# A change to a kernel

A Trainium2 kernel in raw Bass. Each change is traced through the code before it is run; then its result is given, and at the end why.

## The inputs

From the reference program:

~~~python
D_MODEL = 1024
BATCH = 1
SEQ = 512
DEPTH = 2
HEAD_DIM = 64
FOX_HEADS = 8
NSA_HEADS = 8
NSA_KV_HEADS = 2
NSA_GROUP = NSA_HEADS // NSA_KV_HEADS
CMP_BLOCK = 32
CMP_STRIDE = 16
CMP_HIDDEN = 4 * HEAD_DIM
SEL_BLOCK = 64
SEL_TOPK = 16
WINDOW = 512
Q_BLOCK = 128
ROPE_THETA = 500000.0
ROPE_DIM = HEAD_DIM // 4
D_FF = 4 * D_MODEL
RMS_EPS = 1e-6
FORGET_BIAS_INIT = 3.0
FORCE_SCORE = 1e6
NEG_BIG = -1e30
FOX_W = FOX_HEADS * HEAD_DIM
NSA_W = NSA_HEADS * HEAD_DIM
KV_W = NSA_KV_HEADS * HEAD_DIM
SPLITS = (FOX_W, FOX_W, FOX_W, FOX_HEADS, NSA_W, 6 * KV_W, 3 * NSA_HEADS, D_MODEL, D_MODEL)
D_IN = sum(SPLITS)
GRID_W = 64
ROPE_THETA_2 = 10000.0
EPS = 1e-6
PLE_DIM = 256
MLA_HEADS = 8
MLA_Q_LORA = 256
MLA_KV_LORA = 128
MLA_NOPE = 64
MLA_ROPE = 32
MLA_V = 64
GLA_HEADS = 4
GLA_DK = 64
GLA_DV = 128
GLA_GATE_RANK = 16
GLA_GATE_NORM = 16.0
GLA_CHUNK = 64
GQA_HEADS = 16
GQA_KV_HEADS = 4
GQA_HEAD_DIM = 64
N_EXPERTS = 16
EC_CAPACITY_FACTOR = 2
EXPERT_FF = 1024
def setup_inputs(seed=0):
    out = dict(first_inputs(seed))
    for name, value in second_inputs(seed + 1).items():
        if name != "x":
            out[name + "_2"] = value
    return out
def setup_inputs(seed=0):
    import zlib
    import numpy as np
    out = dict(_drawn_inputs(seed))
    spreads = {}
    factors = {'norm_mix': 5.205,
     'b_forget': 3.276,
     'cmp_pos': 8.0,
     'cmp_b1': 8.0,
     'cmp_b2': 6.051,
     'norm_mlp': 3.282,
     'mla_q_norm_2': 8.0,
     'mla_kv_norm_2': 8.0,
     'gla_gate_b_fwd_2': 8.0,
     'gla_gate_w_bwd_2': 3.178,
     'gla_gate_b_bwd_2': 8.0,
     'gla_norm_2': 8.0,
     'gqa_q_norm_2': 8.0,
     'gqa_k_norm_2': 8.0,
     'ple_gate_b_2': 8.0}
    for name, (base, spread) in spreads.items():
        noise = np.random.default_rng([zlib.crc32(name.encode()), seed]).standard_normal(out[name].shape)
        drawn = base * np.exp(spread * noise) if base else spread * noise
        out[name] = __import__('jax').numpy.asarray(drawn.astype(out[name].dtype))
    for name, factor in factors.items():
        out[name] = (out[name] * factor).astype(out[name].dtype)
    return out
~~~

## The kernel

This version passes the check below. Parts that the changes do not touch are left out, as marked.

~~~python
from contextlib import ExitStack, contextmanager
import itertools
import numpy as np
import concourse.bass as bass
from concourse import mybir
F32 = mybir.dt.float32
F32R = mybir.dt.float32r
U32 = mybir.dt.uint32
ALU = mybir.AluOpType
ACT = mybir.ActivationFunctionType
AX = mybir.AxisListType
P = 128
T = 512
TT = T // P
D = 1024
DC = D // P
BANK = 512
NB = 8
# ... lines 19 to 38 left out
GC = 64
# ... lines 40 to 46 left out
class Chain:
    def __init__(self, eng, sem, base=0):
        self.eng, self.sem, self.n = eng, sem, base
    def step(self, ins):
        ins.then_inc(self.sem, 1)
        self.n = self.n + 1
        return ins
    def wait(self):
        self.eng.wait_ge(self.sem, self.n)
    def link(self, ins):
        self.step(ins)
        self.wait()
def runs_of(sems):
    runs = []
# ... lines 61 to 67 left out
def stage(nc, label, names, clear=()):
    with ExitStack() as ctx:
        sems = {n: ctx.enter_context(nc.semaphore(f"{label}_{n}_{next(SERIAL)}")) for n in names.split()}
        with nc.Block() as block:
            yield block, Names(**sems)
        for run in runs_of(list(sems.values()) + list(clear)):
            nc.sync.sem_clear(run)
        nc.all_engine_barrier(sem_only=True)
# ... lines 76 to 94 left out
    def prefetch(self, eng, tiles, n=RING):
# ... lines 96 to 100 left out
def out(rows, cols, mm, a=None, v=None, behind=0, run=None, bank=None, first=True, final=True, needs=None):
    return Names(rows=rows, cols=cols, mm=mm, a=a, v=v, behind=behind, run=run, bank=bank, first=first, final=final, needs=needs)
def tile(kc, n, load, outs, fence=False, raw=False):
    return Names(kc=kc, n=n, load=load, outs=outs, fence=fence, raw=raw)
def flips(C, src, dst, n=DC, loads=()):
    return Names(C=C, src=src, dst=dst, n=n, loads=list(loads), rms=None)
# ... lines 107 to 109 left out
    rows = norm_rows_of(ring)
    return Names(C=C, src=lambda i, j: rows[:, i, j * P:(j + 1) * P], dst=h, n=DC,
                 loads=[(gain, gain_dram.rearrange("(j p) -> p j", p=P))], rms=Names(gain=gain))
def beside(names, sp, pe, act, dve, pool, sp_after=()):
    return Names(names=names, sp=sp, pe=pe, act=act, dve=dve, pool=pool, sp_after=dict(sp_after))
def gemm(nc, label, ps, ring, tiles, pre=0, nxt=(), lead=None, also=(), side=None, banks=NB):
# ... lines 116 to 119 left out
    with ExitStack() as ctx:
# ... lines 121 to 133 left out
        last = [sum(len(os) for os in outs_of[:n + 1]) for n in range(len(tiles))]
# ... lines 135 to 141 left out
        parts = min(4, first)
# ... lines 143 to 149 left out
        bank = [k % banks if o.bank is None else o.bank for k, o in enumerate(outs)]
        before = [max((j for j in range(k) if bank[j] == bank[k] and (outs[j].a or outs[j].v)), default=None) for k in range(len(outs))]
        names = "out_done hi_done split evac_a evac_v chain_a chain_v loaded also flipped lead_hi lead_done"
        with stage(nc, label, f"{names} {side.names}" if side else names, clear=ready) as (block, s):
# ... lines 154 to 235 left out
            def _(act):
                chain = Chain(act, s.chain_a)
# ... lines 238 to 274 left out
            def _(dve):
                chain = Chain(dve, s.chain_v)
# ... lines 277 to 321 left out
    return out(rows, T, [m for j, k in enumerate(ks) for m in products(w[:, j, c0:c0 + rows], acts[:, k, :])], **evac)
def tm(w, acts, i, c0, cols, ks, **evac):
    return out(P, cols, [m for j, k in enumerate(ks) for m in products(acts[:, k, i * P:(i + 1) * P], w[:, j, c0:c0 + cols])], **evac)
def to(dst, eng, scale=1.0, func=ACT.Copy):
# ... lines 326 to 328 left out
def split_into(nc, label, jobs):
    with stage(nc, label, "hi_done done") as (block, s):
# ... lines 331 to 335 left out
        def _(dve):
            for n, (src, dst, scale) in enumerate(jobs):
                dve.wait_ge(s.hi_done, n + 1)
                if scale is None:
                    ins = dve.tensor_tensor(dst.lo, src, dst.hi.bitcast(F32), ALU.subtract)
                else:
                    ins = dve.scalar_tensor_tensor(dst.lo, src, scale, dst.hi.bitcast(F32), ALU.mult, ALU.subtract)
# ... lines 343 to 368 left out
def attention(nc, label, ps, C, groups, kind, oT, ring, nxt, cmp=None, scratch=None):
# ... lines 370 to 387 left out
    with ExitStack() as ctx:
# ... lines 389 to 402 left out
        with stage(nc, label, names) as (block, s):
# ... lines 404 to 416 left out
            def _(pe):
                def scores(u):
                    g, i = units[u]
                    n = keys(i)
                    if u >= 2:
                        pe.wait_ge(s.exped, 2 * (u - 1))
                    banks = [ps[:, S_BANK + 2 * (u % 2) + a, :] for a in range(2)]
                    more = []
                    for a in range(2):
                        if groups[g].bias:
                            more.append((a, *groups[g].bias(a, n), 0, n))
                    for a in range(2):
                        if kind == "causal":
                            more.append((a, C.ident_r[:, :], C.tri_neg[:, :], n - P, n))
                    for a in range(2):
                        q, k = groups[g].qk(a)
                        mm = pe.matmul(banks[a][:, 0:n], q[:, i * P:(i + 1) * P], k[:, 0:n], start=True, stop=not more)
                    if cmp and u == 0:
                        pe.wait_ge(s.sel_made, 1)
                    for j, (a, lhsT, rhs, lo, hi) in enumerate(more):
                        mm = pe.matmul(banks[a][:, lo:hi], lhsT, rhs, start=False, stop=(j >= len(more) - 2))
                    mm.then_inc(s.scored, 1)
# ... lines 439 to 449 left out
                def mix(g, kb):
                    opens = g == 0 or closes(g - 1)
                    if kb == 0:
                        landed(pe, TT * g + TT - 1)
                        if cmp and g == 0:
                            pe.wait_ge(s.c_copied, 2)
                        if opens and chunks_done[g] - closes(g) > 1:
                            pe.wait_ge(s.o_done, chunks_done[g] - closes(g) - 1)
                        if pieces[g]:
                            r = groups[g].cmp
                            for a in range(2):
                                mm = pe.matmul(ps[64 * a:64 * a + 64, bank_of(g), :], cmp.v[r, :], pcT[r, a, :], start=True, stop=False)
                            mm.then_inc(s.mixed, 1)
                    q0 = first_q(kb)
                    for a in range(2):
                        mm = pe.matmul(ps[64 * a:64 * a + 64, bank_of(g), q0:T], groups[g].v(a, kb), probsT[:, g % sets, a, kb, q0:T],
                                       start=(opens and kb == 0 and not pieces[g]), stop=(closes(g) and kb == TT - 1))
                    mm.then_inc(s.mixed, 1)
# ... lines 468 to 499 left out
            def _(act):
                def exponentials(u):
# ... lines 502 to 508 left out
                    for a in range(2):
                        act.activation(probs[:, u % (LAG + 1), a, 0:n], ps[:, S_BANK + 2 * (u % 2) + a, 0:n], ACT.Exp,
                                       bias=top[:, u % 8, a:a + 1], accum_out=total[:, u % 8, a:a + 1],
                                       scale=groups[g].sharp(i)[:, a:a + 1] if groups[g].sharp else 1.0).then_inc(s.exped, 1)
# ... lines 513 to 520 left out
                def keep(g):
                    if closes(g):
                        act.wait_ge(s.mixed, mixed_by[g])
                        act.activation(oT.hi[:, groups[g].chunk, :], ps[:, bank_of(g), :], ACT.Copy).then_inc(s.o_hi, 1)
# ... lines 525 to 555 left out
            def _(dve):
# ... lines 557 to 580 left out
                def keep(g):
                    if closes(g):
                        c = groups[g].chunk
                        dve.wait_ge(s.o_hi, chunks_done[g])
                        dve.tensor_tensor(oT.lo[:, c, :], ps[:, bank_of(g), :], oT.hi[:, c, :].bitcast(F32), ALU.subtract).then_inc(s.o_done, 1)
                v = pc[:, :, :, :, :].rearrange("p a i r n -> p (a i r) n") if cmp else None
                for step in range(nu + LAG + 2 + TT):
# ... lines 588 to 603 left out
                    if cmp and step == C_SCORES + 2:
# ... lines 605 to 610 left out
                        for a in range(2):
                            ins = dve.tensor_tensor(r[:, a], r[:, a], cmp.gate[:, a], ALU.mult)
# ... lines 613 to 620 left out
    act_chain.link(act.activation(t, t, ACT.Exp, scale=-1.0))
    act.activation(t, t, ACT.Ln, bias=1.0).then_inc(dve_ready, 1)
# ... lines 623 to 632 left out
def block1_layer(nc, ps, ring, C, x, I, l, pre, nxt):
    with ExitStack() as ctx:
# ... lines 635 to 640 left out
        with ExitStack() as c2:
# ... lines 642 to 688 left out
            with ExitStack() as c3:
# ... lines 690 to 692 left out
                groups = []
                for c in range(4):
                    groups.append(Names(chunk=c, qk=lambda a, c=c: (qa[rows(a), c, :], ka[rows(a), c, :]),
                                        v=lambda a, kb, c=c: va[:, kb, 128 * c + 64 * a:128 * c + 64 * a + 64],
                                        bias=lambda a, n, c=c: (sel[:, 2 * c + a, :], negc[:, 0:n]), gate=None, cmp=None, sharp=None))
                for c in range(4):
                    for b, kk in ((1, ksd), (2, kwd)):
                        groups.append(Names(chunk=4 + c, qk=lambda a, c=c, kk=kk: (qb[rows(a), c, :], kk[rows(a), c // 2, :]),
                                            v=lambda a, kb, c=c, b=b: vsw[:, kb, (b - 1) * 128 + c // 2 * 64:(b - 1) * 128 + c // 2 * 64 + 64],
                                            bias=None, gate=lambda a, i, c=c, b=b: g[:, i, 6 * c + 3 * a + b:6 * c + 3 * a + b + 1],
# ... lines 703 to 705 left out
                attention(nc, "at", ps, C, groups, "causal", h, ring, y_tiles, cmp, kvc)
        with ExitStack() as c2:
            mixed = pair(nc, c2, "mixed", [P, DC, T])
# ... lines 709 to 733 left out
        tiles = up_tiles[0] + down_tiles[0] + up_tiles[1] + down_tiles[1]
# ... lines 735 to 741 left out
def mix_tiles(I, l, sga, sgb):
# ... lines 743 to 745 left out
    def second(j):
        def v(e, p, st):
            mixed = mixed_of[0]
# ... lines 749 to 754 left out
    tiles = [tile(4, 512, lambda slot, name=name, c=c: [(slot, W(I[name][l], 4, 512 * c, 512))],
                  lambda w, m=m, c=c, evac=evac: [out(P, T, [q for k in range(4) for q in products(w[:, k, j * P:(j + 1) * P], oT_of[0][:, 4 * m + k, :])],
                                                      **evac(4 * c + j)) for j in range(4)])
             for c in range(2) for m, (name, evac) in enumerate((("w_o_fox", first), ("w_o_nsa", second)))]
    return tiles, mixed_of, oT_of
def residual_tiles(w, actT, chunks, add, row0=0, needs=None, pairwise=False):
    held, quarters = [], chunks // 4
    def piece(w, c, i, q, **more):
        return out(P, 512, [m for j in range(4) for m in products(actT[:, 4 * q + j, i * P:(i + 1) * P], w[:, j, :])],
                   bank=4 * c + i, first=(q == 0), needs=needs(q) if needs and c == 0 and i == 0 else None, **more)
# ... lines 765 to 784 left out
def rms_beside(C, ring, x, junk, front, back):
    rows, st = norm_rows_of(ring), C.norm_st
    SUMS, BIAS, STD = 0, 2, 3
    def square(c, i):
        def go(act, s):
            act.wait_ge(s.evac_v, s.done_v[(front if c == 0 else back) + i])
            act.activation(junk(c, i), x[:, i, 512 * c:512 * c + 512], ACT.Square, accum_out=st[:, SUMS + c, i:i + 1]).then_inc(s.n_squared, 1)
            if c == 1:
                act.wait_ge(s.n_squared, TT + i + 1)
                act.wait_ge(s.n_bias, 1)
                act.activation(st[:, STD, i:i + 1], st[:, SUMS + 1, i:i + 1], ACT.Sqrt, scale=1.0 / D, bias=st[:, BIAS, i:i + 1]).then_inc(s.n_std, 1)
# ... lines 796 to 799 left out
    def scale(*tokens):
        def go(dve, s):
            for i in tokens:
                dve.wait_ge(s.n_std, i + 1)
                dve.reciprocal(C.rstd[:, i:i + 1], st[:, STD, i:i + 1]).then_inc(s.n_rstd, 1)
# ... lines 805 to 809 left out
def first_rows(nc, C, x, ring, nxt):
    rows, st = norm_rows_of(ring), C.norm_st
    with stage(nc, "n0", "squared std rstd scaled") as (block, s):
# ... lines 813 to 816 left out
        def _(act):
            for i in range(TT):
                act.activation(rows[:, i, :], x[:, i, :], ACT.Square, accum_out=st[:, 0, i:i + 1]).then_inc(s.squared, 1)
                act.wait_ge(s.squared, i + 1)
                act.activation(st[:, 1, i:i + 1], st[:, 0, i:i + 1], ACT.Sqrt, scale=1.0 / D, bias=C.eps[:, :]).then_inc(s.std, 1)
        @block.vector
        def _(dve):
            for i in range(TT):
                dve.wait_ge(s.std, i + 1)
                dve.reciprocal(C.rstd[:, i:i + 1], st[:, 1, i:i + 1]).then_inc(s.rstd, 1)
                dve.wait_ge(s.rstd, i + 1)
                dve.tensor_scalar(rows[:, i, :], x[:, i, :], C.rstd[:, i:i + 1], None, ALU.mult).then_inc(s.scaled, 1)
def final_norm_beside(C, x, grow, gain_dram, at):
    def sp(sp, s):
        sp.dma_start(grow[:, :], gain_dram.rearrange("(a n) -> a n", a=1).broadcast_to([P, D])).then_inc(s.n_gain, 16)
    def scale(i):
# ... lines 833 to 837 left out
def layer_norm_beside(nc, ctx, C, x, gain_dram, bias_dram, label):
    FRONT, BACK = 4, 10
    rows = ctx.enter_context(sbuf(nc, f"{label}_rows", [P, 2, D], F32))
    stats = ctx.enter_context(sbuf(nc, f"{label}_stats", [P, TT, 2, 6], F32))
    st = ctx.enter_context(sbuf(nc, f"{label}_st", [P, TT, 4], F32))
    def sp(sp, s):
        for n, dram in enumerate((gain_dram, bias_dram)):
            sp.dma_start(rows[:, n, :], dram.rearrange("(a n) -> a n", a=1).broadcast_to([P, D])).then_inc(s.l_rows, 16)
# ... lines 846 to 854 left out
    def finish(dve, s, i):
# ... lines 856 to 860 left out
        dve.reciprocal(st[:, i, 3:4], st[:, i, 2:3]).then_inc(s.l_less, 1)
        dve.wait_ge(s.l_less, 2 * i + 2)
        dve.scalar_tensor_tensor(d, d, st[:, i, 3:4], rows[:, 1, :], ALU.mult, ALU.add).then_inc(s.l_done, 1)
    def row(i, both=True):
# ... lines 865 to 868 left out
    def deviation(i):
        def go(act, s):
            act.wait_ge(s.l_moments, i + 1)
            act.activation(st[:, i, 2:3], st[:, i, 1:2], ACT.Sqrt, bias=C.eps[:, :]).then_inc(s.l_std, 1)
# ... lines 873 to 875 left out
def compress_tables(nc, ctx, I, l, b1):
    def sb(name, shape):
        return ctx.enter_context(sbuf(nc, name, shape, F32))
    cols = sb("ccols", [P, 32])
# ... lines 880 to 882 left out
    rows = [(t.fb, I["b_forget"][l].rearrange("(h a) -> h a", a=1))]
# ... lines 884 to 911 left out
def prepare_beside(ps, C, I, fg, g, kvc, negc, rotated, sga, sgb, tail, small, small_loads):
# ... lines 913 to 928 left out
    def load_small(sp, s):
        for dst, src in loads:
            sp.dma_start(dst, src).then_inc(s.small_in, 16)
# ... lines 932 to 959 left out
    def pool(pool, s):
        pool.memset(tmp, 0.0).then_inc(s.r_zeroed, 1)
        pool.memset(ones, 1.0).then_inc(s.zeroed, 1)
        pool.memset(h_tm, 0.0).then_inc(s.zeroed, 1)
        pool.memset(negc[:, :].bitcast(F32), 0.0).then_inc(s.zeroed, 1)
        pool.memset(kcmp, 0.0).then_inc(s.zeroed, 1)
        pool.memset(vcmp, 0.0).then_inc(s.zeroed, 1)
# ... lines 967 to 977 left out
    def blocks_ready(pe, s):
        pe.wait_ge(s.blocks, 1)
        pe.wait_ge(s.small_in, 16 * len(loads))
    def gelu_ready(act, s):
        act.wait_ge(s.zeroed, 5)
# ... lines 983 to 1004 left out
    def forget(act, s):
        c = Chain(act, s.f_chain_a)
        act.wait_ge(s.small_in, 16 * len(loads))
# ... lines 1008 to 1015 left out
    def keep_keys(act, s):
        act.wait_ge(s.k_done, 1)
        act.wait_ge(s.zeroed, 5)
        act.activation(kcmp[:, :, 0:N_CMP], ps[:, K_BANK, 0:2 * N_CMP].rearrange("p (g n) -> p g n", g=2), ACT.Identity, bias=b2k).then_inc(s.k_kept, 1)
    def forget_done(act, s):
        act.wait_ge(s.f_done, 1)
    def make_blocks(dve, s):
        dve.wait_ge(s.small_in, 16 * len(loads))
        dve.wait_ge(s.evac_a, s.done_a[OUT_BLOCKS])
        dve.wait_ge(s.evac_v, s.done_v[OUT_BLOCKS])
        for a in range(2):
            for n in range(2):
                v = kvc[:, 2 * a + n, :].rearrange("p (m t two) -> p t m two", t=8, two=2)
                for half in range(2):
                    ins = dve.tensor_tensor(blk[:, a, 8 * half:8 * half + 8, n * N_CMP:(n + 1) * N_CMP], v[:, :, half:half + N_CMP, 0],
                                            pos[:, a, 8 * half:8 * half + 8].unsqueeze(2).broadcast_to([P, 8, N_CMP]), ALU.add)
        ins.then_inc(s.blocks, 1)
    def sum_logs(dve, s):
# ... lines 1034 to 1039 left out
        dve.wait_ge(s.zeroed, 5)
# ... lines 1041 to 1043 left out
    def keep_values(dve, s):
        dve.wait_ge(s.v_done, 1)
        dve.wait_ge(s.zeroed, 5)
        for n in range(4):
            ins = dve.tensor_tensor(vcmp[32 * n:32 * n + N_CMP, :], ps[0:N_CMP, V_BANK, n // 2 * HD:(n // 2 + 1) * HD], b2v[0:N_CMP, :], ALU.add)
# ... lines 1049 to 1063 left out
def sums_norm(nc, label, ps, C, jobs, add, back, ring=None, nxt=()):
    n_jobs, m = len(jobs), back.shape[0]
    with ExitStack() as ctx:
# ... lines 1067 to 1069 left out
        with stage(nc, label, "squared ones_ready summed std inverse split spread scaled") as (block, s):
# ... lines 1071 to 1075 left out
            def _(act):
                for n, (x, _) in enumerate(jobs):
                    if n >= 4:
                        act.wait_ge(s.summed, n - 3)
                    act.activation(sq[:, n % 4, :], x, ACT.Square).then_inc(s.squared, 1)
                act.activation(back_r[:, :, :], back, ACT.Copy).then_inc(s.ones_ready, 1)
                act.wait_ge(s.summed, n_jobs)
                act.activation(r[:, 0, :], ps[0:m, 0, :], ACT.Sqrt, bias=C.eps[0:m, :]).then_inc(s.std, 1)
            @block.vector
            def _(dve):
                dve.wait_ge(s.std, 1)
                dve.reciprocal(r[:, 1, :], r[:, 0, :]).then_inc(s.inverse, 1)
                dve.wait_ge(s.inverse, 1)
                dve.tensor_copy(rs.hi[:, :], r[:, 1, :]).then_inc(s.inverse, 1)
                dve.wait_ge(s.inverse, 2)
                dve.tensor_tensor(rs.lo[:, :], r[:, 1, :], rs.hi[:, :].bitcast(F32), ALU.subtract).then_inc(s.split, 1)
                for n, (x, gain) in enumerate(jobs):
                    dve.wait_ge(s.spread, n + 1)
                    dve.scalar_tensor_tensor(x, x, gain, ps[:, 1 + n % 7, :], ALU.mult, ALU.mult).then_inc(s.scaled, 1)
            @block.tensor
            def _(pe):
# ... lines 1097 to 1101 left out
                for n in range(n_jobs):
                    if n >= 7:
                        pe.wait_ge(s.scaled, n - 6)
                    pe.matmul(ps[:, 1 + n % 7, :], back_r[:, n, :], rs.hi[:, :], start=True, stop=False)
                    pe.matmul(ps[:, 1 + n % 7, :], back_r[:, n, :], rs.lo[:, :], start=False, stop=True).then_inc(s.spread, 1)
def even_beside(nc, ctx, ps, C, I, x, ring, n_split, cq, ckv, cs, gq, gk, lr, og, gains, add, back):
# ... lines 1108 to 1114 left out
    tot, dec = sb("tot", [P, 2, 2, T // GC]), sb("dec", [P, 2, 2, T // GC])
# ... lines 1116 to 1124 left out
    squares = [first_ex[:, 0, :], first_ex[:, 1, :], spare[:, 3, :]]
# ... lines 1126 to 1130 left out
    qg = [la[:, 0:2, :], gq]
    kg = [la[:, 2:4, :], gk]
    def sp(sp, s):
        sp.dma_start(grow[:, :], I["norm_final"].rearrange("(a n) -> a n", a=1).broadcast_to([P, D])).then_inc(s.n_gain, 16)
# ... lines 1135 to 1142 left out
    def square_queries(act, s):
# ... lines 1144 to 1146 left out
        act.activation(squares[0], chunks[0], ACT.Square).then_inc(s.e_squared, 1)
        act.wait_ge(s.evac_v, s.done_v[1])
        act.activation(squares[1], chunks[1], ACT.Square).then_inc(s.e_squared, 1)
    def square_keys(act, s):
        act.wait_ge(s.evac_a, s.done_a[2])
        act.activation(squares[2], chunks[2], ACT.Square).then_inc(s.e_squared, 1)
    def gate(act, s, c, d):
        act.wait_ge(s.e_z, at(c, d) + 1)
        act.activation(la[:, at(c, d), :], ps[:, SUM_BANK + (at(c, d) + 1) % 4, :], ACT.Identity, bias=gb[:, d, c:c + 1]).then_inc(s.e_gate, 1)
    def sums_and_gates(pe, s):
        pe.wait_ge(s.e_tables, landed)
        for n in range(3):
            pe.wait_ge(s.e_squared, n + 1)
            pe.matmul(ps[0:2, SUM_BANK, :], add[:, n, :], squares[n], start=(n == 0), stop=(n == 2)).then_inc(s.e_summed, 1)
# ... lines 1161 to 1166 left out
    def roots_and_gates(act, s):
        act.wait_ge(s.e_summed, 3)
        act.activation(roots[:, 0, :], ps[0:2, SUM_BANK, :], ACT.Sqrt, bias=C.eps[0:2, :]).then_inc(s.e_std, 1)
        for n in range(3):
            gate(act, s, n // 2, n % 2)
    def sigmoids(act, s):
# ... lines 1173 to 1176 left out
        act.activation(spare[:, :, :], spare[:, :, :], ACT.Exp, scale=-1.0).then_inc(s.e_log, 1)
        act.wait_ge(s.e_log, 2)
        for n in range(4):
            act.activation(spare[:, n, :], spare[:, n, :], ACT.Ln, bias=1.0).then_inc(s.e_log, 1)
    def inverses(dve, s):
        dve.wait_ge(s.e_std, 1)
        dve.reciprocal(roots[:, 1, :], roots[:, 0, :]).then_inc(s.e_inverse, 1)
# ... lines 1184 to 1194 left out
    def scale(dve, s):
        for n, chunk in enumerate(chunks):
            dve.wait_ge(s.e_spread, n + 1)
            dve.scalar_tensor_tensor(chunk, chunk, gains[:, n:n + 1], ps[:, SPREAD_BANK + n, :], ALU.mult, ALU.mult).then_inc(s.e_scaled, 1)
    def round_chunks(act, s):
        act.wait_ge(s.e_scaled, 3)
        for n, chunk in enumerate(chunks):
            act.activation(cs.hi[:, n, :], chunk, ACT.Copy).then_inc(s.e_hi, 1)
    def rest_of_chunks(dve, s):
        for n, chunk in enumerate(chunks):
            dve.wait_ge(s.e_hi, n + 1)
            dve.tensor_tensor(cs.lo[:, n, :], chunk, cs.hi[:, n, :].bitcast(F32), ALU.subtract).then_inc(s.e_lo, 1)
    def logs(dve, s):
        ch = Chain(dve, s.e_chain)
        for n in range(4):
            dve.wait_ge(s.e_log, 3 + n)
            ch.link(dve.scalar_tensor_tensor(la[:, n, :], la[:, n, :], 0.0, spare[:, n, :], ALU.min, ALU.subtract))
            ch.link(dve.tensor_scalar(la[:, n, :], la[:, n, :], 1.0 / 16.0, None, ALU.mult))
    def scans(dve, s):
        ch = Chain(dve, s.e_chain, 8)
        for n in range(4):
            ch.step(dve.tensor_tensor_scan(cum[:, n, :], reset[:, :], la[:, n, :], 0.0, ALU.mult, ALU.add))
    def totals(dve, s):
        ch = Chain(dve, s.e_chain, 12)
        ch.wait()
        ch.link(dve.tensor_copy(tot[:, :, :, :].rearrange("p c d n -> p (c d) n"), cum[:, :, GC - 1::GC]))
        for c in range(2):
            ch.link(dve.tensor_tensor(la[:, at(c, 1), :], la[:, at(c, 1), :], cum[:, at(c, 1), :], ALU.subtract))
            v = "p (n m) -> p n m"
            ch.link(dve.tensor_tensor(cum[:, at(c, 1), :].rearrange(v, m=GC), la[:, at(c, 1), :].rearrange(v, m=GC),
                                      tot[:, c, 1, :].unsqueeze(2).broadcast_to([P, T // GC, GC]), ALU.add))
    def left_over(dve, s):
        for n, (c, d) in enumerate(jobs):
            v3 = "p (n m) -> p n m"
            dve.tensor_tensor(spare[:, n, :].rearrange(v3, m=GC), tot[:, c, d, :].unsqueeze(2).broadcast_to([P, T // GC, GC]),
                              cum[:, at(c, d), :].rearrange(v3, m=GC), ALU.subtract).then_inc(s.e_left, 1)
    def decays(act, s):
        act.wait_ge(s.e_left, 1)
        act.activation(dec[:, :, :, :], tot[:, :, :, :], ACT.Exp).then_inc(s.e_dec, 1)
    def exponentials(*ns):
        def go(act, s):
            if ns[0] == 0:
                decays(act, s)
            for n in ns:
# ... lines 1239 to 1246 left out
                act.activation(ex[n % 2][:, 1, :], cum[:, at(c, d), :], ACT.Exp, scale=-1.0).then_inc(s.e_exped, 1)
                act.activation(spare[:, n, :], spare[:, n, :], ACT.Exp).then_inc(s.e_exped, 1)
        return go
    def mix(*ns):
        def go(dve, s):
            for n in ns:
                c, d = jobs[n]
                dve.wait_ge(s.e_exped, 3 * n + 3)
                if n == 0:
                    dve.wait_ge(s.evac_a, s.done_a[6])
                    dve.wait_ge(s.evac_v, s.done_v[7])
                dve.tensor_tensor(spare[:, n, :], gk[:, c, :], spare[:, n, :], ALU.mult)
                dve.tensor_tensor(qg[d][:, c, :], gq[:, c, :], ex[n % 2][:, 0, :], ALU.mult)
                dve.tensor_tensor(kg[d][:, c, :], gk[:, c, :], ex[n % 2][:, 1, :], ALU.mult).then_inc(s.e_mixed, 1)
        return go
# ... lines 1262 to 1272 left out
            act.activation(cum[:, at(*jobs[n]), :], ps[:, FLIP_BANK + n, :], ACT.Copy).then_inc(s.e_kept, 1)
        return go
    def keep_v(n):
        def go(dve, s):
            dve.wait_ge(s.e_flipped, n + 1)
            dve.tensor_copy(cum[:, at(*jobs[n]), :], ps[:, FLIP_BANK + n, :])
        return go
    def then(*parts):
        def go(eng, s):
            for part in parts:
                part(eng, s)
        return go
    def pool(pool, s):
        for n in range(LAST - RING + 1, LAST + 1):
            pool.wait_ge(s.split, n_split(n))
            pool.memset(ring.slots[:, n % RING, :], 0.0)
    names = ("n_gain n_x e_tables e_ones e_squared e_summed e_std e_inverse e_split e_spread e_scaled e_hi e_lo e_z e_gate e_log e_chain e_left "
             "e_dec e_exped e_mixed e_flipped e_kept")
    side = beside(names, sp,
                  {5: sums_and_gates, 7: last_gate, 8: spread, 21: flip(0, 1), 23: flip(2, 3)},
                  {3: square_queries, 4: square_keys, 6: roots_and_gates, 7: sigmoids, 10: round_chunks, 15: exponentials(0, 1), 17: exponentials(2, 3),
                   22: keep_a(0), 24: keep_a(2)},
                  {2: final_norm(0), 3: final_norm(1), 4: final_norm(2), 5: final_norm(3), 7: inverses, 9: scale, 10: logs, 11: scans,
                   13: totals, 14: then(rest_of_chunks, left_over), 16: mix(0), 17: mix(1), 19: mix(2), 20: mix(3),
                   22: keep_v(1), 24: keep_v(3)},
                  pool, {3: load_tables})
    side.update(qg=qg, kg=kg, kut=cum[:, :, :].rearrange("p (c d) t -> p c d t", c=2), dec=dec)
    return side
def gla(nc, ps, ring, C, I, G, v, r, og, nxt):
    nch = T // GC
    with ExitStack() as ctx:
        def sb(name, shape, dt=F32):
            return ctx.enter_context(sbuf(nc, name, shape, dt))
        qg, kg, kut, dec = G.qg, G.kg, G.kut, G.dec
        st = ring.slots[:, :, :].rearrange("p (a b) (n e) -> p a b n e", a=2, n=nch)
# ... lines 1308 to 1322 stand in the diff
            def _(pool):
# ... lines 1324 to 1409 stand in the diff
    return [tile(DC, 256, lambda slot: [(slot, W(w_in, DC, E["cq"], 256))], None),
            tile(DC, 192, lambda slot: [(slot[:, :, 0:160], W(w_in, DC, E["ckv"], 160)), (slot[:, :, 160:192], W(w_in, DC, E["lr"], 32))], None)]
def mla_tiles(w_uq, w_ukv, cs, late):
    sc = 96 ** -0.5
    def two_heads(dst, c, eng):
        def a(e, p, st):
            e.activation(dst[0:HD, 2 * c, :], p[0:HD], ACT.Copy)
            return e.activation(dst[0:HD, 2 * c + 1, :], p[HD:P], ACT.Copy)
        def v(e, p, st):
            e.tensor_copy(dst[0:HD, 2 * c, :], p[0:HD])
            return e.tensor_copy(dst[0:HD, 2 * c + 1, :], p[HD:P])
        return dict(a=a) if eng == "A" else dict(v=v)
    def scaled_heads(dst, c):
        def a(e, p, st):
            e.activation(dst[0:HD, 2 * c, :], p[0:HD], ACT.Copy, scale=sc)
            return e.activation(dst[0:HD, 2 * c + 1, :], p[HD:P], ACT.Copy, scale=sc)
        return dict(a=a)
    def by_part(w, kc, order):
        def load(slot):
            moves = []
            for k in range(kc):
                src, c = w[k * P:(k + 1) * P, :].rearrange("p (h e) -> p h e", h=8), 0
                for a, b in order:
                    moves.append((slot[:, k, c:c + 8 * (b - a)].rearrange("p (h e) -> p h e", h=8), src[:, :, a:b]))
                    c += 8 * (b - a)
            return moves
        return load
    def queries(w):
        qh, _, _, turned = late
        return ([fm(w, cs, P * g, P, range(2), **to(turned[:, g, :], "AV"[g], sc)) for g in range(2)]
                + [fm(w, cs, 256 + P * c, P, range(2), **scaled_heads(qh, c)) for c in range(4)])
    def keys_and_values(w):
        _, kh, vm, _ = late
        return ([fm(w, cs[:, 2:3, :], P * c, P, range(1), **two_heads(kh, c, "AV"[c % 2])) for c in range(4)]
                + [out(P, 512, products(cs[:, 2, i * P:(i + 1) * P], w[:, 0, 512:1024]), **to(vm[:, i, :], "VA"[i % 2])) for i in range(TT)])
# ... lines 1445 to 1447 left out
def ropes_beside(nc, ctx, ps, qh, kh, kx, turned, perm, cos, sin):
    tmp = ctx.enter_context(sbuf(nc, "turn_tmp", [P, 3, T], F32))
    rope_rows = slice(HD, 96)
# ... lines 1451 to 1466 left out
    def turn_queries(g):
        def go(dve, s):
# ... lines 1469 to 1472 left out
            for a in range(4):
                rows = slice(32 * a, 32 * a + 32)
# ... lines 1475 to 1484 left out
def even_mixer(nc, outer, ps, ring, C, I, x, mixT, og, nxt):
    w_in, w_uq, w_ukv = I["w_in_even_2"][0], I["w_uq_2"][0], I["w_ukv_2"][0]
    E = EVEN
    with ExitStack() as ctx:
# ... lines 1489 to 1493 left out
        with ExitStack() as c2:
# ... lines 1495 to 1499 left out
            with ExitStack() as c3:
                h = pair(nc, c3, "xT_e", [P, DC, T])
                def tokens(c0, dst):
                    return tile(DC, 256, lambda slot: [(slot, W(w_in, DC, c0, 256))],
                                lambda w: [tm(w, h, i, 0, 256, range(DC), **to(dst[:, i, :], "AV"[i % 2])) for i in range(TT)])
                def features(c0, dst, scale=1.0):
                    return tile(DC, 256, lambda slot: [(slot, W(w_in, DC, c0, 256))],
                                lambda w: [fm(w, h, 128 * j, P, range(DC), **to(dst[:, j, :], "AV"[j], scale)) for j in range(2)])
                tiles = [
                    features(E["cq"], cq),
                    tile(DC, 192, even_tiles(I)[1].load,
                         lambda w: [fm(w, h, 0, P, range(DC), **to(ckv[:, 0, :], "A")),
# ... lines 1512 to 1528 left out
        groups = [Names(chunk=c, qk=lambda a, c=c: (qh[:, 2 * c + a, :], kh[:, 2 * c + a, :]),
                        v=lambda a, kb, c=c: vm[:, kb, HD * (2 * c + a):HD * (2 * c + a) + HD], bias=None, gate=None, cmp=None, sharp=None) for c in range(4)]
        attention(nc, "mla", ps, C, groups, "full", mixT, ring, nxt)
# ... lines 1532 to 1534 left out
def odd_mixer(nc, ps, ring, C, I, x, mixT, nxt):
    w_in = I["w_in_odd_2"][0]
    with ExitStack() as ctx:
# ... lines 1538 to 1562 left out
        groups = [Names(chunk=c, qk=lambda a, c=c: (q[rows(a), c, :], k[rows(a), c // 2, :]),
# ... lines 1564 to 1567 left out
def heads_beside(nc, ctx, ps, C, I, q, k, rq):
# ... lines 1569 to 1572 left out
    before = [sum(x.shape[1] for x, _ in turning[:n]) for n in range(len(turning) + 1)]
# ... lines 1574 to 1578 left out
    gn = [I[n][0].rearrange("(d a) -> d a", a=1) for n in ("gqa_q_norm_2", "gqa_k_norm_2")]
# ... lines 1580 to 1612 left out
    def square_keys(act, s):
# ... lines 1614 to 1617 left out
        for m in range(4):
            act.activation(sq[:, m, :], k[:, m, :], ACT.Square).then_inc(s.n_squared, 1)
# ... lines 1620 to 1644 left out
    def root_keys(act, s):
        act.wait_ge(s.n_summed, 1)
        act.activation(rk[:, :, :], k_sums, ACT.Sqrt, scale=1.0 / HD, bias=C.eps[:, :]).then_inc(s.n_std, 1)
    def root_queries(g):
        def go(act, s):
            act.wait_ge(s.n_summed, g + 2)
            act.activation(rq[:, :, 4 * g:4 * g + 4], q_sums[g % 2][:, :, 4 * g:4 * g + 4], ACT.Sqrt, bias=ones[:, 2:3]).then_inc(s.n_std, 1)
        return go
    def invert_keys(dve, s):
        dve.wait_ge(s.n_std, 1)
        dve.reciprocal(rk[:, :, :], rk[:, :, :]).then_inc(s.n_inverse, 1)
    def invert_queries(g):
        def go(dve, s):
            dve.wait_ge(s.n_std, g + 2)
            dve.reciprocal(rq[:, :, 4 * g:4 * g + 4], rq[:, :, 4 * g:4 * g + 4]).then_inc(s.n_inverse, 1)
# ... lines 1660 to 1720 left out
def route_beside(nc, ctx, ps, C, x, xT, pt, pT, pb, I, iota, pos, aff_s, xs, E, i):
# ... lines 1722 to 1813 left out
    def softmax(dve, s):
# ... lines 1815 to 1820 left out
        dve.tensor_tensor(lg[:, :, :], lg[:, :, :], mx[:, 0, :].unsqueeze(2).broadcast_to(tri), ALU.subtract).then_inc(s.less_max, 1)
# ... lines 1822 to 1824 left out
        dve.tensor_tensor(aff[:, :, :], lg[:, :, :], mx[:, 2, :].unsqueeze(2).broadcast_to(tri), ALU.mult).then_inc(s.aff_done, 1)
# ... lines 1826 to 1880 left out
def experts(nc, ps, ring, C, w1, w3, w2, x, xs, iota, pos, aff_s, E, i, gain, bias, store=None, nxt=()):
    order = (w1, w3, w2)
    quarters = D // 256
    pairs, turns, W2_PAIR = quarters * len(order), NE // 2, 2 * quarters
    per = 2 * pairs
# ... lines 1886 to 1888 left out
    with ExitStack() as ctx:
# ... lines 1890 to 1896 left out
        rows, y, st = sb("ln2_rows", [P, 2, D]), sb("ln2_y", [P, TT, D]), sb("ln2_st", [P, 5, TT])
# ... lines 1898 to 1915 left out
        def last(it):
            return isinstance(it, int) and it == turns - 1
        names = "tiles_done pos_staged aff_staged selected sel_flipped selT_done weighed g_done gathered xe_done silu hid_done flipped hidT_done ye_hi ye_done scattered added n_rows n_sum n_mean n_squares n_std n_rstd n_less n_done stored"
        with stage(nc, f"ex{i}", names, clear=ready) as (block, s):
# ... lines 1920 to 1922 left out
            def _(sp):
# ... lines 1924 to 1936 left out
                for n, dram in enumerate((gain, bias)):
                    sp.dma_start(rows[:, n, :], dram.rearrange("(a n) -> a n", a=1).broadcast_to([P, D])).then_inc(s.n_rows, 16)
# ... lines 1939 to 1963 left out
            def _(pe):
# ... lines 1965 to 1988 left out
                def turn(it):
                    for m in range(pairs):
# ... lines 1991 to 1993 left out
                        if m == W2_PAIR:
                            if not last(it):
                                pe.wait_ge(s.selected, it + 1)
                                pe.wait_ge(s.silu, it + 1)
# ... lines 1998 to 2041 left out
            def _(act):
# ... lines 2043 to 2046 left out
                def turn(it):
# ... lines 2048 to 2050 left out
                    act.activation(gate[:, :, :], ps[:, H1_BANK:H1_BANK + 2, :], ACT.Silu).then_inc(s.silu, 1)
# ... lines 2052 to 2059 left out
                    act.activation(ye.hi[:, :], ps[:, Y_BANK:Y_BANK + 2, :].rearrange("p b n -> p (b n)"), ACT.Copy,
                                   scale=g_now[:, :]).then_inc(s.ye_hi, 1)
# ... lines 2062 to 2066 left out
                for t in range(TT):
# ... lines 2068 to 2070 left out
                    act.activation(junk[:, t, :], x[:, t, :], ACT.Square, bias=col(LESS_MEAN, t), accum_out=col(SQUARES, t)).then_inc(s.n_squares, 1)
                    act.wait_ge(s.n_squares, t + 1)
                    act.activation(col(STD, t), col(SQUARES, t), ACT.Sqrt, scale=1.0 / D, bias=C.eps[:, :]).then_inc(s.n_std, 1)
            @block.vector
            def _(dve):
# ... lines 2076 to 2078 left out
                def add(count, n, bank=None):
                    dve.wait_ge(s.scattered, count)
                    d = x[:, n // 2, 512 * (n % 2):512 * (n % 2) + 512]
                    dve.tensor_tensor(d, d, ps[:, TR_BANK + n % 2 if bank is None else bank, :], ALU.add).then_inc(s.added, 1)
                def turn(it):
# ... lines 2084 to 2093 left out
                    dve.wait_ge(s.silu, it + 1)
# ... lines 2095 to 2127 left out
def ple_tiles(I, i, xT, pT, pb, C, x, pg):
    def gate(w, n, t):
        cols = slice(256 * n, 256 * n + 256)
# ... lines 2131 to 2133 left out
    def embed(w, hf, t):
        cols = slice(512 * hf, 512 * hf + 512)
# ... lines 2136 to 2140 left out
        return out(P, 512, [m for k in range(2) for m in products(pT[0][:, k, t * P:(t + 1) * P], w[:, k, cols])], v=v)
# ... lines 2142 to 2179 left out
def build(nc, I, result, sizes=None):
# ... lines 2181 to 2183 left out
        ps = ctx.enter_context(nc.psum_tensor("ps", [P, NB, BANK], F32))
        ring = Ring(nc, ctx)
        x = sb("x", [P, TT, D])
        columns = sb("columns", [P, 32])
        C = Names(ident=sb("ident", [P, P]), ones=sb("ones", [P, P]), cmp_row=columns[:, 0:1], eps=columns[:, 1:2], rstd=columns[:, 4:8],
                  norm_st=columns[:, 8:24].rearrange("p (a t) -> p a t", a=4),
                  **{n: ctx.enter_context(sbuf(nc, n, shape, F32R)) for n, shape in
                     (("ident_r", [P, P]), ("tri_neg", [P, P]), ("cmp_neg", [P, TT, 32]))})
# ... lines 2192 to 2231 left out
    for n, rot, rows, starts, size in ((2, 32, list(range(16)) * 8, (0, 32, 64, 96), P), (3, 64, list(range(32)) * 4, (0, 64), P)):
        ax = rot // 2
        base = np.float32(10000.0) ** (-np.arange(0, ax, 2, dtype=np.float32) / np.float32(ax))
        row, col = np.arange(T) // 64, np.arange(T) % 64
# ... lines 2236 to 2244 left out
        add = np.zeros((P, len(row_of), m), np.float32)
# ... lines 2246 to 2266 left out
~~~

## The check

Each version is built for the chip and then run in the instruction-level simulator with its race detector on. The run must end, and the outputs must be finite and agree with the reference within bounds. A version can fail by a data race, a semaphore race, a deadlock, NaN or inf, wrong values, a read of memory that it has not written, or a refusal by the build. The simulator fills memory that was never written with NaN and refuses most reads of bytes that still belong to an earlier tile.

## Change 1, to the kernel above

~~~diff
--- before.py
+++ after.py
@@ -1308,15 +1308,22 @@
         att = sb("att", [P, 2, 2, 2 * P])
         mask = sb("gmask", [P, 2, 2, 2 * P])
         gn, sg, sm = sb("gnorm", [P, P]), sb("gsq", [P, TT, 512]), sb("gsm", [P, 3, TT, 4])
-        with stage(nc, "gs", "small_in zeroed grown updated scored masked out_done squares reduced std chain silu chain_p") as (block, s):
-            order = [[(n, n + 1) for n in range(nch - 1)], [(n, n - 1) for n in range(nch - 1, 0, -1)]]
+        S_BANK_G, O_BANK_G = 3, 4
+        groups = [(i, d) for i in range(TT) for d in range(2)]
+        order = [[(n, n + 1) for n in range(nch - 1)], [(n, n - 1) for n in range(nch - 1, 0, -1)]]
+        updates = [(step, d, c) for step in range(nch - 1) for d in range(2) for c in range(2)]
+        def grown_at(m):
+            return ps[:, m % 6 // 2, 256 * (m % 2):256 * (m % 2) + 256]
+        def group_behind(m):
+            return m // 3 if m % 3 == 2 and m // 3 < len(groups) else None
+        with stage(nc, "gs", "small_in zeroed grown updated scored masked mixed out_done squares reduced std inverse scaled silu") as (block, s):
             @block.sync
             def _(sp):
                 with nc.allow_non_contiguous_dma("small tables"):
-                    sp.dma_start(gn[:, :], I["gla_norm_2"][0].rearrange("(a n) -> a n", a=1).broadcast_to([P, P])).then_inc(s.small_in, 16)
                     for d in range(2):
                         for h in range(4):
                             sp.dma_start(mask[:, d, h % 2, h // 2 * P:(h // 2 + 1) * P], I["c_gmask"][d]).then_inc(s.small_in, 16)
+                    sp.dma_start(gn[:, :], I["gla_norm_2"][0].rearrange("(a n) -> a n", a=1).broadcast_to([P, P])).then_inc(s.small_in, 16)
                 sp.wait_ge(s.out_done, TT)
                 ring.prefetch(sp, nxt)
             @block.gpsimd
@@ -1324,86 +1331,90 @@
                 pool.memset(att[:, :, :, :], 0.0).then_inc(s.zeroed, 1)
             @block.tensor
             def _(pe):
-                m = 0
-                for step in range(nch - 1):
-                    for d in range(2):
-                        n, _ = order[d][step]
+                def scores(g):
+                    i, d = groups[g]
+                    if g:
+                        pe.wait_ge(s.masked, g)
+                    for h in range(4):
+                        rows = slice(64 * (h % 2), 64 * (h % 2) + 64)
+                        mm = pe.matmul(ps[:, S_BANK_G, 256 * (h % 2) + h // 2 * P:256 * (h % 2) + (h // 2 + 1) * P],
+                                       kg[d][rows, h // 2, i * P:(i + 1) * P], qg[d][rows, h // 2, i * P:(i + 1) * P], start=True, stop=True)
+                    mm.then_inc(s.scored, 1)
+                def mix(g):
+                    i, d = groups[g]
+                    pe.wait_ge(s.masked, g + 1)
+                    for h in range(4):
+                        mm = pe.matmul(ps[:, O_BANK_G + i, h * P:(h + 1) * P], att[:, d, h % 2, h // 2 * P:(h // 2 + 1) * P],
+                                       v[:, i, h * P:(h + 1) * P], start=(h == 0 and d == 0), stop=False, skip_group_check=True)
+                    mm.then_inc(s.mixed, 1)
+                def states(i):
+                    parts = [(n, c, d) for n in (2 * i, 2 * i + 1) for c in range(2) for d in range(2) if (d, n) not in ((0, 0), (1, nch - 1))]
+                    for n, c, d in parts:
                         b = (n % 2) * GC
-                        for c in range(2):
-                            if m >= NB:
-                                pe.wait_ge(s.updated, m - NB + 1)
-                            pe.matmul(ps[:, m % NB, 0:256], kut[b:b + GC, c, d, n // 2 * P:(n // 2 + 1) * P],
-                                      v[b:b + GC, n // 2, c * 256:(c + 1) * 256], start=True, stop=True).then_inc(s.grown, 1)
-                            m += 1
-                pe.wait_ge(s.updated, m)
-                def scores(i):
-                    for d in range(2):
-                        if i > 0:
-                            pe.wait_ge(s.masked, 2 * (i - 1) + d + 1)
-                        for h in range(4):
-                            rows = slice(64 * (h % 2), 64 * (h % 2) + 64)
-                            mm = pe.matmul(ps[:, 2 * d + h % 2, h // 2 * P:(h // 2 + 1) * P], kg[d][rows, h // 2, i * P:(i + 1) * P],
-                                           qg[d][rows, h // 2, i * P:(i + 1) * P], start=True, stop=True)
-                        mm.then_inc(s.scored, 1)
+                        mm = pe.matmul(ps[b:b + GC, O_BANK_G + i, c * 256:(c + 1) * 256], qg[d][:, c, n * GC:(n + 1) * GC],
+                                       st[:, d, c, n, :], start=False, stop=((n, c, d) == parts[-1]), skip_group_check=True)
+                    mm.then_inc(s.out_done, 1)
+                for m, (step, d, c) in enumerate(updates):
+                    n, _ = order[d][step]
+                    b = (n % 2) * GC
+                    if m >= 6:
+                        pe.wait_ge(s.updated, m - 5)
+                    pe.matmul(grown_at(m), kut[b:b + GC, c, d, n // 2 * P:(n // 2 + 1) * P],
+                              v[b:b + GC, n // 2, c * 256:(c + 1) * 256], start=True, stop=True).then_inc(s.grown, 1)
+                    g = group_behind(m)
+                    if g is not None:
+                        scores(g)
+                        if g:
+                            mix(g - 1)
+                mix(len(groups) - 1)
+                pe.wait_ge(s.updated, len(updates))
                 for i in range(TT):
-                    scores(i)
-                    pe.wait_ge(s.masked, 2 * i + 2)
-                    o = ps[:, 4 + i, :]
-                    for h in range(4):
-                        for d in range(2):
-                            pe.matmul(o[:, h * P:(h + 1) * P], att[:, d, h % 2, h // 2 * P:(h // 2 + 1) * P], v[:, i, h * P:(h + 1) * P],
-                                      start=(h == 0 and d == 0), stop=False, skip_group_check=True)
-                    for n in (2 * i, 2 * i + 1):
-                        b = (n % 2) * GC
-                        for c in range(2):
-                            for d in range(2):
-                                mm = pe.matmul(o[b:b + GC, c * 256:(c + 1) * 256], qg[d][:, c, n * GC:(n + 1) * GC],
-                                               st[:, d, c, n, :], start=False, stop=(n % 2 == 1 and c == 1 and d == 1), skip_group_check=True)
-                    mm.then_inc(s.out_done, 1)
+                    states(i)
             @block.scalar
             def _(act):
                 act.activation(r[:, :, :], r[:, :, :], ACT.Silu).then_inc(s.silu, 1)
                 for i in range(TT):
                     act.wait_ge(s.out_done, i + 1)
-                    act.activation(sg[:, i, :], ps[:, 4 + i, :], ACT.Square).then_inc(s.squares, 1)
-                act.wait_ge(s.reduced, 1)
-                act.activation(sm[:, 1, :, :], sm[:, 0, :, :], ACT.Sqrt, scale=1.0 / 128, bias=C.eps[:, :]).then_inc(s.std, 1)
+                    act.activation(sg[:, i, :], ps[:, O_BANK_G + i, :], ACT.Square).then_inc(s.squares, 1)
+                    act.wait_ge(s.reduced, i + 1)
+                    act.activation(sm[:, 1, i, :], sm[:, 0, i, :], ACT.Sqrt, scale=1.0 / 128, bias=C.eps[:, :]).then_inc(s.std, 1)
             @block.vector
             def _(dve):
-                ch = Chain(dve, s.chain)
-                m = 0
-                for step in range(nch - 1):
-                    for d in range(2):
-                        n, to = order[d][step]
-                        for c in range(2):
-                            dve.wait_ge(s.grown, m + 1)
-                            if step:
-                                dve.wait_ge(s.updated, m - 3)
-                            for a in range(2):
-                                rows, cols = slice(64 * a, 64 * a + 64), slice(128 * a, 128 * a + 128)
-                                last = dve.scalar_tensor_tensor(st[rows, d, c, to, cols], st[rows, d, c, n, cols],
-                                                                dec[rows, c, d, n:n + 1], ps[rows, m % NB, cols], ALU.mult, ALU.add)
-                            last.then_inc(s.updated, 1)
-                            m += 1
-                dve.wait_ge(s.zeroed, 1)
-                dve.wait_ge(s.small_in, 16 * 9)
+                def keep(g):
+                    i, d = groups[g]
+                    if g == 0:
+                        dve.wait_ge(s.zeroed, 1)
+                        dve.wait_ge(s.small_in, 16 * 9)
+                    dve.wait_ge(s.scored, g + 1)
+                    if g >= 2:
+                        dve.wait_ge(s.mixed, g - 1)
+                    dve.copy_predicated(att[:, d, :, :], mask[:, d, :, :].bitcast(U32),
+                                        ps[:, S_BANK_G, :].rearrange("p (a n) -> p a n", a=2)).then_inc(s.masked, 1)
+                for m, (step, d, c) in enumerate(updates):
+                    n, to = order[d][step]
+                    dve.wait_ge(s.grown, m + 1)
+                    if step:
+                        dve.wait_ge(s.updated, m - 3)
+                    for a in range(2):
+                        rows, cols = slice(64 * a, 64 * a + 64), slice(128 * a, 128 * a + 128)
+                        last = dve.scalar_tensor_tensor(st[rows, d, c, to, cols], st[rows, d, c, n, cols],
+                                                        dec[rows, c, d, n:n + 1], grown_at(m)[rows, cols], ALU.mult, ALU.add)
+                    last.then_inc(s.updated, 1)
+                    g = group_behind(m)
+                    if g is not None:
+                        keep(g)
+                dve.wait_ge(s.silu, 1)
                 for i in range(TT):
-                    for d in range(2):
-                        dve.wait_ge(s.scored, 2 * i + d + 1)
-                        if i:
-                            dve.wait_ge(s.out_done, i)
-                        dve.copy_predicated(att[:, d, :, :], mask[:, d, :, :].bitcast(U32),
-                                            ps[:, 2 * d:2 * d + 2, 0:256]).then_inc(s.masked, 1)
-                dve.wait_ge(s.squares, TT)
-                dve.tensor_reduce(sm[:, 0, :, :], sg[:, :, :].rearrange("p i (h e) -> p i h e", h=4), AX.X, ALU.add).then_inc(s.reduced, 1)
-                dve.wait_ge(s.std, 1)
-                dve.wait_ge(s.silu, 1)
-                ch.link(dve.reciprocal(sm[:, 2, :, :], sm[:, 1, :, :]))
-                for i in range(TT):
+                    dve.wait_ge(s.squares, i + 1)
+                    dve.tensor_reduce(sm[:, 0, i, :], sg[:, i, :].rearrange("p (h e) -> p h e", h=4), AX.X, ALU.add).then_inc(s.reduced, 1)
+                    dve.wait_ge(s.std, i + 1)
+                    dve.reciprocal(sm[:, 2, i, :], sm[:, 1, i, :]).then_inc(s.inverse, 1)
+                    dve.wait_ge(s.inverse, i + 1)
                     for h in range(4):
-                        dve.scalar_tensor_tensor(sg[:, i, h * P:(h + 1) * P], ps[:, 4 + i, h * P:(h + 1) * P], sm[:, 2, i, h:h + 1],
-                                                 gn[:, :], ALU.mult, ALU.mult)
-                    ch.link(dve.tensor_copy(sm[:, 0, i, 0:1], sm[:, 2, i, 0:1]))
+                        last = dve.scalar_tensor_tensor(sg[:, i, h * P:(h + 1) * P], ps[:, O_BANK_G + i, h * P:(h + 1) * P], sm[:, 2, i, h:h + 1],
+                                                        gn[:, :], ALU.mult, ALU.mult)
+                    last.then_inc(s.scaled, 1)
+                    dve.wait_ge(s.scaled, i + 1)
                     dve.tensor_tensor(og[:, i, :], sg[:, i, :], r[:, i, :], ALU.mult)
 def even_tiles(I):
     w_in, E = I["w_in_even_2"][0], EVEN
~~~

### Trace

1. Hunks in order.
 - Names: `S_BANK_G, O_BANK_G = 3, 4`; `groups` holds eight (i, d) pairs; `updates` holds 7·2·2 = 28 entries. `grown_at(m)` gives bank `m % 6 // 2`, half `m % 2`.
 - Semaphores: `mixed`, `inverse`, `scaled` are added; `chain`, `chain_p` are removed.
 - SP: the `gn` load moves behind the eight mask loads.
 - PE: growths use halves of banks 0 to 2; scores use bank 3; mixes use banks 4 to 7, interleaved with the growths; `states` comes last and leaves out the initial states.
 - ACT: Square and Sqrt run per token tile.
 - DVE: `keep(g)` is interleaved with the updates; the norm tail runs per tile.

2. SP tables. There are 8 mask loads and one `gn` load, 9·16 = 144. `keep(0)` waits `small_in` for `16 * 9`, the full total, so the order of the loads does not matter. `gn` is read later on the same DVE queue. Closed.

3. Growth slots by hand, nch = 8.
 - m=0: bank 0, columns 0:256. m=1: bank 0, 256:512. m=2, 3: bank 1. m=4, 5: bank 2. m=6: bank 0, 0:256 again.
 - Reuse: at m=6 PE waits `updated` ≥ 1, so update 0 has read its half. At m=27 (bank 1, upper half) it waits ≥ 22, so update 21, the previous owner, is done. Bytes are never overwritten early.

4. Does anything keep PE out of a bank that DVE is reading? Growth 0 carries `.then_inc(s.grown, 1)`. DVE waits `dve.wait_ge(s.grown, m + 1)`, that is 1, and then reads `grown_at(0)[rows, cols]` in bank 0 on partitions 0 to 63, then 64 to 127. PE issues growth 1 with no wait, since `if m >= 6` is false. It writes bank 0, columns 256:512, all 128 partitions. DVE update 0 has no wait for growth 1 and growth 1 has none for update 0. The two are unordered in the same bank and quadrants.

5. The same on reuse. Growth 6 needs only `updated` ≥ 1, while DVE update 1 may be reading the other half of bank 0. Growth 8 waits ≥ 3 (update 2) and writes bank 1 while update 3 may read bank 1. A middle trip, m=14 (bank 1, lower half), waits ≥ 9, so update 8 is done but update 9, in bank 1's upper half, is not covered. The Trainium skill's PSUM page counts a TensorE write beside a VectorE access in one bank × quadrant as a collision, even at disjoint columns. The removed layout `ps[:, m % NB, 0:256]` gave each growth in flight its own bank, and its wait covered the bank's only reader. That protection is gone.

6. Score bank. `scores(g)` uses operand rows 0:64 for even h and 64:128 for odd h, all writing bank 3 over all output partitions. The removed `2 * d + h % 2` kept the two row halves in separate banks. No wait stands between h=0 and h=1. The TensorE part of the skill's PSUM page says different row tiles may not write one bank at once, and issue order does not cover that case. This is a second bank conflict, PE against PE. For growths, both members of a pair share n, so they use the same operand rows.

7. Does DVE meet PE in bank 3? `scores(g)` waits `masked` ≥ g, so copy g-1 has finished. `keep(g)` waits `scored` ≥ g+1, which rides on the last of four in-order matmuls. Those waits close it.

8. `att` reuse. g=2 rewrites `att[:, 0]`, last read by `mix(0)`; `dve.wait_ge(s.mixed, g - 1)` asks for 1. g=7 asks for 6, so mixes 0 to 5 are done. `mix(g)` waits `masked` ≥ g+1. The last, `mix(7)`, waits 8. Ordered.

9. Deadlock? `group_behind` fires at m=2, 5, …, 23 for g=0 to 7.
 - m=2: PE issues `scores(0)`; DVE finishes updates 0 to 2, then `keep(0)`.
 - m=5: PE waits masked 1, runs `scores(1)` and `mix(0)`. DVE needs grown 6, already issued.
 - m=8: PE waits updated 3 and masked 2; `keep(1)` follows update 5 and needs scored 2, already given.
 - m=23: `scores(7)` needs masked 7; `keep(6)` follows update 20 and needs mixed 5. Each wait looks at an earlier item, so no cycle.

10. Accumulation. `mix` with h=0, d=0 has start and clears bank 4+i; h=1 to 3 with d=0 find clear bits and overwrite; d=1 adds. The states add later with no start. For i=0 the (d, n) = (0, 0) parts are dropped, for i=3 the (1, 7) parts. These are the initial states; their zeroing stands in left-out or unchanged lines. Their values would add nothing if zero. For i=3 `parts[-1]` is (7, 1, 0), which carries stop. `states` starts after updated 28, so every `st` block is written.

11. Shapes. Score column `256 * (h % 2) + h // 2 * P` matches the view `"p (a n) -> p a n"` and `att[:, d, h % 2, ...]`. The copy reads one PSUM tensor and writes SBUF. Legal.

12. Tail. Square i waits `out_done` i+1, reduce waits squares i+1, Sqrt waits reduced i+1, the reciprocal waits std i+1, and its reader waits inverse i+1. The product waits scaled i+1, raised by the last of four in-order DVE operations. PE at `states(i+1)` is in another bank. `silu` is waited before `r` is read. Nothing opens here.

13. Weighing. Deadlock, values and byte reuse close. Growth 1 against update 0 is met first, in bank 0, with no ordering wait; the row-half writes into bank 3 follow. The forecast is a data race by PSUM bank conflict. The doubt is whether the detector judges banks or only bytes, since the bytes themselves are disjoint.

Verdict before the run: it fails with a data race (chance of passing: 27 in 100).

### Result

The version failed with a data race.

~~~text
PsumBankConflict: PSUM bank conflict (core 0): PE WRITE(ps) and the earlier PE WRITE(ps) both use PSUM bank 3, partitions 0-31, and nothing orders them: the earlier instruction is PE instruction #8083 and engine PE is only synchronized with PE instructions through #8079. PSUM collision: two Tensor Engine matmuls from different row tiles (stationary operands at SBUF partitions 0 and 64, tiling mode 64x128) write the same PSUM bank quadrant (partitions 0-127 and 0-127) without ordering. The PE array runs different row tiles of one tiling mode concurrently; on trn2 this is NRT error 1004 (PSUM_COLLISION) at 4 or more fp32 columns per matmul and silently wrong sums at 1-2 columns.
Prior Instruction I-14132 :  PE Matmult out=[dt.float32@ps_set+1536:[[4096, 128], [1, 128]]] in=[dt.float32@la_310_set:[[2048, 64], [1, 128]], dt.float32@la_310_set+1024:[[2048, 64], [1, 128]]] start_tensor_calc=True stop_tensor_calc=True tile_size=(64, 128) tile_position=(0, 0) 
Current Instruction I-14133 :  PE Matmult out=[dt.float32@ps_set+1792:[[4096, 128], [1, 128]]] in=[dt.float32@la_310_set+131072:[[2048, 64], [1, 128]], dt.float32@la_310_set+132096:[[2048, 64], [1, 128]]] start_tensor_calc=True stop_tensor_calc=True tile_size=(64, 128) tile_position=(64, 0) 
~~~

## Trying a fix

Step 6 found it: earlier PE instruction #8083, row tile 0, writes `ps_set+1536`; the current matmul, row tile 64, writes `+1792`, both bank 3, `h=0` and `h=1`. A repair needs a bank per row half, plus pairwise growth waits for steps 4 and 5.

~~~diff
--- before.py
+++ after.py
@@ -1309,10 +1309,10 @@
         mask = sb("gmask", [P, 2, 2, 2 * P])
         gn, sg, sm = sb("gnorm", [P, P]), sb("gsq", [P, TT, 512]), sb("gsm", [P, 3, TT, 4])
-        S_BANK_G, O_BANK_G = 3, 4
+        S_BANK_G, O_BANK_G = 2, 4
         groups = [(i, d) for i in range(TT) for d in range(2)]
         order = [[(n, n + 1) for n in range(nch - 1)], [(n, n - 1) for n in range(nch - 1, 0, -1)]]
         updates = [(step, d, c) for step in range(nch - 1) for d in range(2) for c in range(2)]
         def grown_at(m):
-            return ps[:, m % 6 // 2, 256 * (m % 2):256 * (m % 2) + 256]
+            return ps[:, m // 2 % 2, 256 * (m % 2):256 * (m % 2) + 256]
         def group_behind(m):
             return m // 3 if m % 3 == 2 and m // 3 < len(groups) else None
@@ -1338,5 +1338,5 @@
                     for h in range(4):
                         rows = slice(64 * (h % 2), 64 * (h % 2) + 64)
-                        mm = pe.matmul(ps[:, S_BANK_G, 256 * (h % 2) + h // 2 * P:256 * (h % 2) + (h // 2 + 1) * P],
+                        mm = pe.matmul(ps[:, S_BANK_G + h % 2, h // 2 * P:(h // 2 + 1) * P],
                                        kg[d][rows, h // 2, i * P:(i + 1) * P], qg[d][rows, h // 2, i * P:(i + 1) * P], start=True, stop=True)
                     mm.then_inc(s.scored, 1)
@@ -1358,6 +1358,6 @@
                     n, _ = order[d][step]
                     b = (n % 2) * GC
-                    if m >= 6:
-                        pe.wait_ge(s.updated, m - 5)
+                    if m >= 4 and m % 2 == 0:
+                        pe.wait_ge(s.updated, m - 2)
                     pe.matmul(grown_at(m), kut[b:b + GC, c, d, n // 2 * P:(n // 2 + 1) * P],
                               v[b:b + GC, n // 2, c * 256:(c + 1) * 256], start=True, stop=True).then_inc(s.grown, 1)
@@ -1390,8 +1390,8 @@
                         dve.wait_ge(s.mixed, g - 1)
                     dve.copy_predicated(att[:, d, :, :], mask[:, d, :, :].bitcast(U32),
-                                        ps[:, S_BANK_G, :].rearrange("p (a n) -> p a n", a=2)).then_inc(s.masked, 1)
+                                        ps[:, S_BANK_G:S_BANK_G + 2, 0:256]).then_inc(s.masked, 1)
                 for m, (step, d, c) in enumerate(updates):
                     n, to = order[d][step]
-                    dve.wait_ge(s.grown, m + 1)
+                    dve.wait_ge(s.grown, m // 2 * 2 + 2)
                     if step:
                         dve.wait_ge(s.updated, m - 3)
~~~

Scores of the two row halves go to banks 2 and 3. Growth pairs alternate banks 0 and 1: DVE waits for both growths, and PE waits for both updates before reuse, so no bank has two parties. The new risk is a deadlock where a group stands inside a pair, as at m=2 or m=8: update 8 needs grown 10, but growth 9 sits behind waits met after update 5. No cycle appears; a further hidden fault is the remaining doubt. Chance of passing: 88 in 100.

The patched version passed the check.

The run confirms that the patched version builds and passes; it was not run on a chip. It cures the bank 3 fault. The growth hunks close what steps 4 and 5 traced, but no run tested them alone. They give up some overlap: update 0 now waits for growth 1 too, and at most four growths can be outstanding instead of six. The interleaving with `scores` and `mix` stays. The printed lines show no other place to mend.

## Why change 1 failed

The Trainium skill's PSUM page gives the deciding rule: different row tiles may not write one bank quadrant at once, software must order them, and disjoint columns are no defence. Before the change, `2 * d + h % 2` gave each row half its own bank, and the wait on `masked` ordered one token tile's scores after the copies of the last. On a chip, matmuls of 128 fp32 columns are in the range where the page measured a collision error.

The trace in hindsight. Step 6 decided it and named the two row halves in bank 3.

Step 13 is false in "is met first, in bank 0": the check stopped on the PE pair in bank 3. PE needs no DVE result between growth 0 and `scores(0)`, so it likely got there before update 0 read.

The conflict of growth 1 with update 0 in step 4, and those of growths 8 and 14 in step 5, stand by the code but were not reported. Step 5 is false about growth 6: PE has already waited `masked` ≥ 1 in `scores(1)` behind growth 5, and `keep(0)` follows update 2 on the in-order DVE queue, so update 1 is done.

Step 6 compares only growths within a pair. Across reuse, growth 3 (n=7, rows 64:128) and growth 8 (n=2, rows 0:64) share bank 1, and `updated` ≥ 3 does not cover growth 3. The patched version closes this as well: PE waits `updated` ≥ m-2 at each even m from 4, so both updates of the bank's previous pair, and hence both its growths, are done.

The doubt whether disjoint bytes escape the detector is settled for two unordered PE writes from different row tiles of one tiling mode in one bank quadrant: they do not.

To carry over. When a change packs matmul outputs from operands at partitions 0 and 64 into one PSUM bank and quadrant, check that a wait orders the two row halves or give each its own bank. When two growths share a bank and quadrant, also check that each reader is ordered against both writes, and that reuse is ordered after both readers.
